# A change to a kernel

A Trainium2 kernel in raw Bass. Each change is traced through the code before it is run; then its result is given, and at the end why.

## The inputs

From the reference program:

~~~python
D_MODEL = 1024
BATCH = 1
SEQ = 512
DEPTH = 1
HEAD_DIM = 64
A_HEADS = D_MODEL // (2 * HEAD_DIM)
A_KV_HEADS = max(1, A_HEADS // 4)
A_WINDOW = 128
B_HEADS = D_MODEL // (2 * HEAD_DIM)
B_PATTERNS = ((128, 1), (512, 4), (2048, 16))
BLOCK = 128
ROPE_THETA = 10000.0
EPS = 1e-6
NEG = -1e30
A_WIDTH = A_HEADS * HEAD_DIM
A_KV_WIDTH = A_KV_HEADS * HEAD_DIM
B_WIDTH = B_HEADS * HEAD_DIM
MIX_WIDTH = A_WIDTH + B_WIDTH
IN_SPLITS = (A_WIDTH, A_KV_WIDTH, A_KV_WIDTH, A_WIDTH, B_WIDTH, B_WIDTH, B_WIDTH, B_WIDTH)
IN_WIDTH = sum(IN_SPLITS)
DEPTH_2 = 2
GRID_W = 64
CTX_LEN = 256
D_CONV = 512
CONV_K = 31
D_SSD = 512
SSD_HEADDIM = 64
SSD_HEADS = D_SSD // SSD_HEADDIM
SSD_GROUPS = 2
SSD_STATE = 128
SSD_CONV_K = 5
SSD_CHUNK = 128
D_BC = SSD_GROUPS * SSD_STATE
D_XBC = D_SSD + 2 * D_BC
D_MIX = D_CONV + D_SSD
D_IN = 2 * D_CONV + D_SSD + D_XBC + 2 * SSD_HEADS
MOE_GROUPS = 4
MOE_PER_GROUP = 4
N_EXPERTS = MOE_GROUPS * MOE_PER_GROUP
MOE_TOPK = 2
EXPERT_FF = 256
def setup_inputs(seed=0):
    out = dict(first_inputs(seed))
    for name, value in second_inputs(seed + 1).items():
        if name != "x":
            out[name + "_2"] = value
    return out
def setup_inputs(seed=0):
    import zlib
    import numpy as np
    out = dict(_drawn_inputs(seed))
    spreads = {}
    factors = {'q_norm_a': 5.551,
     'k_norm_a': 6.275,
     'sinks_a': 8.0,
     'q_norm_b': 5.507,
     'k_norm_b': 5.838,
     'ctx_2': 3.477,
     'c_ctx_2': 3.358,
     'g_mix_2': 5.319,
     'g_ffn_2': 4.681,
     'conv_b_2': 5.504,
     'conv_ln_g_2': 8.0,
     'conv_ln_b_2': 8.0,
     'ssd_conv_b_2': 5.42,
     'd_skip_2': 200.0,
     'ssd_norm_g_2': 7.756,
     'b_router_group_2': 8.0,
     'b_router_expert_2': 8.0,
     'g_final_2': 22.812}
    for name, (base, spread) in spreads.items():
        noise = np.random.default_rng([zlib.crc32(name.encode()), seed]).standard_normal(out[name].shape)
        drawn = base * np.exp(spread * noise) if base else spread * noise
        out[name] = jnp.asarray(drawn.astype(out[name].dtype))
    for name, factor in factors.items():
        out[name] = (out[name] * factor).astype(out[name].dtype)
    return out
~~~

## The kernel

This version passes the check below. Parts that the changes do not touch are left out, as marked.

~~~python
import concourse.bass as bass
from concourse import mybir
from contextlib import ExitStack
F32 = mybir.dt.float32
ALU = mybir.AluOpType
ACT = mybir.ActivationFunctionType
AX = mybir.AxisListType
P = 128
D = 1024
KC = D // P
SEQ, CTX = 512, 256
NXT, NCT = SEQ // P, CTX // P
NT = NXT + NCT
TOK = SEQ + CTX
EPS, LN_EPS = 1e-6, 1e-5
HD = 64
AH = BH = 8
AKV = 2
SCALE = HD ** -0.5
NEG = -1e30
LAYERS = 2
GRID_W = 64
ROWS = SEQ // GRID_W
CK, SK = 31, 5
DC = DS = 512
SH = 8
NS_ = 128
# ... lines 28 to 43 stand in the diff
    def value(self):
        if self.loop is None:
            return self.count
        return self.loop.value(self.sem, self.count)
class Loop:
    def __init__(self, book, name, n):
        self.book, self.name, self.n = book, name, n
        self.i = None
        self.base = {}
        self.local = {}
        self.per = book.known.get(name, {}).get("per", {})
        self.carried = book.known.get(name, {}).get("carry", {})
        self.out = {}
    def value(self, sem, count):
        k = sem.name
        if self.i is None:
            return self.base[k] + (self.n - 1) * self.local.get(k, 0) + count
        return self.base[k] + count + self.i * self.per.get(k, 0)
    def prev(self, name):
        if name not in self.carried:
# ... lines 64 to 69 stand in the diff
    def __init__(self, loop, sem, count):
        self.loop, self.sem, self.count = loop, sem, count
    def value(self):
        return self.loop.value(self.sem, self.count)
class Book:
    def __init__(self, known):
# ... lines 76 to 94 stand in the diff
        if loop is None:
# ... lines 96 to 114 stand in the diff
    with ctx:
        def sem(name):
            return ctx.enter_context(nc.semaphore(name))
        pe = Lane(book, nc.tensor, sem("pe_done"))
        dve = Lane(book, nc.vector, sem("dve_done"))
        act = Lane(book, nc.scalar, sem("act_done"))
        pool = Lane(book, nc.gpsimd, sem("pool_done"))
        sp = nc.sync
        PE, DVE, ACTE, POOL = nc.tensor, nc.vector, nc.scalar, nc.gpsimd
        lanes = [pe, dve, act, pool]
        spl = Lane(book, nc.sync, sem("sync_done"))
        class loop_over:
            def __init__(self, name, n):
                self.loop = Loop(book, name, n)
            def __enter__(self):
                lp = self.loop
                for x in book.lanes:
                    lp.base[x.sem.name] = x.count
                self.cm = nc.Fori(0, lp.n)
                lp.i = self.cm.__enter__()
                book.loop = lp
                return lp
            def __exit__(self, *a):
                lp = self.loop
                self.cm.__exit__(*a)
                book.loop, lp.i = None, None
# ... lines 141 to 147 stand in the diff
        sb = ctx.enter_context(nc.sbuf_tensor("arena", [P, 53200], F32))
        top = [0]
        def place(n):
            at = top[0]
            top[0] += n
            return at
        def view(at, *dims):
            n = 1
            for d in dims:
                n *= d
            v = sb[:, at:at + n]
            if len(dims) == 2:
                v = v.rearrange("p (a b) -> p a b", b=dims[1])
            elif len(dims) == 3:
                v = v.rearrange("p (a b c) -> p a b c", b=dims[1], c=dims[2])
            return v
        NSLOT = 4
        SLOT = KC * 512
        ring_at = place(NSLOT * SLOT)
        resid = view(place(NT * D), NT, D)
        const = view(place(NCONST), NCONST)
        vec = view(place(5 * P), 5 * P)
        bc = view(place(NB), NB)
        mods = view(place(LAYERS * 48 * 2), LAYERS, 48, 2)
        router = view(place(LAYERS * KC * 20), LAYERS, KC, 20)
        gate_at = place(2 * D)
        gates = view(gate_at, 2, D)
        stat_at = place(1024)
        zone = top[0]
        ident = const[:, C_ID:C_ID + P]
        ones = const[:, C_ONE:C_ONE + P]
        psum = [ctx.enter_context(nc.psum_tensor(f"psum{n}", [P, 512], F32)) for n in range(8)]
        bank_free = [None] * 8
        turn = [0]
        def bank():
            n = turn[0] % 8
# ... lines 184 to 191 stand in the diff
            return sb[:, ring_at + n * SLOT:ring_at + n * SLOT + KC * width].rearrange("p (k n) -> p k n", n=width)
        def fetch(src, width):
            n = slot_turn[0] % NSLOT
# ... lines 195 to 203 stand in the diff
        def load(dst, src):
            nc.scalar.dma_start(dst, src).then_inc(s_small, 16)
            small[0] += 16
        load(const, ins["consts"])
        load(resid[:, 0:NXT, :], ins["x"][0].rearrange("(t p) d -> p t d", p=P))
        def load_rows(g, r, src, n):
            load(rows[r:r + n, g, :], src)
        load_rows(0, V_NG, ins["norm_gain"].rearrange("a (k n) -> (a k) n", n=P), 8)
        load_rows(0, V_C, ins["c_2"].rearrange("a (k n) -> (a k) n", n=P), 8)
        load_rows(0, V_CC, ins["c_ctx_2"].rearrange("(k n) -> k n", n=P), 8)
# ... lines 214 to 252 left out
        bank_free[b] = bank_free[b2] = mv
# ... lines 254 to 277 left out
        stats = view(stat_at + 16, 96)
        def rms_rows(tiles, width, src, scratch, at=0, eps=EPS):
            for t in tiles:
                act.need(act.last())
                act.mark(ACTE.activation(scratch, src(t), ACT.Square, accum_out=stats[:, at + t:at + t + 1]))
            a, z = at + tiles[0], at + tiles[-1] + 1
            dve.need(act.last())
            m = dve.mark(DVE.tensor_scalar(stats[:, a:z], stats[:, a:z], 1.0 / width, eps, ALU.mult, ALU.add))
            act.need(m)
            m = act.mark(ACTE.activation(stats[:, a:z], stats[:, a:z], ACT.Sqrt))
            dve.need(m)
            return dve.mark(DVE.reciprocal(stats[:, a:z], stats[:, a:z]))
# ... lines 290 to 328 left out
        hT = view(z, KC, SEQ); z += KC * SEQ
# ... lines 330 to 519 left out
            def value(u):
                k, par, t = units[u]
                kt_ = keys(k, t)
                pe.need(state["pT", u], state.get(("o", u - 2)) or lp.prev(f"o{(u - 2) % 16}"))
                o = psum[O_B[u % 2]][:, 0:HD]
                for j, kt in enumerate(kt_):
                    if k == 0:
                        v = vA[:, kt, bass.ts(i, 1), :].rearrange("p a b -> p (a b)")
                    else:
                        v = vB[:, kt, bass.ts(i, 1), par * HD:(par + 1) * HD].rearrange("p a b -> p (a b)")
                    x = PE.matmul(o, pT[u % NPB][:, j * P:(j + 1) * P], v, start=j == 0, stop=j == len(kt_) - 1)
                state["pv", u] = pe.mark(x)
                dve.need(state["pv", u], state["rec", u])
                g = mix[:, t, k * 512:(k + 1) * 512].rearrange("p (i n) -> p i n", n=P)[:, bass.ts(i, 1), par * HD:(par + 1) * HD]
                g = g.rearrange("p a b -> p (a b)")
                state["o", u] = dve.mark(DVE.scalar_tensor_tensor(g, o, st[:, u, 4:5], g, ALU.mult, ALU.mult))
# ... lines 536 to 552 left out
        def transposed(src, tiles, k_of, dst, dst_k, scale=None):
# ... lines 554 to 586 left out
        for l in range(LAYERS):
# ... lines 588 to 592 left out
            V_GM, V_GF, V_CB, V_LG, V_LB, V_SB, V_SN = vl, vl + 8, vl + 16, vl + 20, vl + 24, vl + 28, vl + 36
# ... lines 594 to 836 left out
            for ts, which in full:
                for t in ts:
# ... lines 839 to 843 left out
                    for d in range(2):
# ... lines 845 to 852 left out
                        for q in range(2):
# ... lines 854 to 861 left out
                            if d:
                                bb, _ = hold
# ... lines 864 to 918 left out
            mt = [q for ts, _ in full for q in ts]
# ... lines 920 to 930 left out
            prod = view(h_at, 4, 512)
            uses = [None] * 4
            for h in range(2):
                w, ready, s = fetch(ins["w_out_2"][l][:, h * 512:(h + 1) * 512], 512)
                pe.need(ready)
                for ts, which in full:
                    for t in ts:
                        b = bank()
                        for k in range(KC):
                            src = cy[:, k, t * P:(t + 1) * P] if k < 4 else syT[:, k - 4, t * P:(t + 1) * P]
                            i = PE.matmul(psum[b][:], src, w[:, k, :], start=k == 0, stop=k == KC - 1)
                        m = pe.mark(i)
                        u = t % 4
                        dve.need(m, uses[u])
                        m1 = dve.mark(DVE.tensor_tensor(prod[:, u, :], psum[b][:], gates[:, which, h * 512:(h + 1) * 512], ALU.mult))
                        bank_free[b] = m1
                        pool.need(m1)
                        r = resid[:, t, h * 512:(h + 1) * 512]
# ... lines 949 to 966 stand in the diff
                n = 1
                for x in dims:
                    n *= x
                v = view(q[0], *dims)
# ... lines 971 to 976 stand in the diff
            m = pe.mark(i)
            def v_op(inst):
                m = dve.mark(inst)
                dve.need(m)
                return m
# ... lines 982 to 988 stand in the diff
                v_op(DVE.tensor_scalar(free, oh[:, :, 0:1], -1.0, 1.0, ALU.mult, ALU.add))
                for j in range(1, n):
                    v_op(DVE.tensor_tensor(oh[:, :, j:j + 1], oh[:, :, j:j + 1], free, ALU.mult))
# ... lines 992 to 998 stand in the diff
            m = act.mark(ACTE.activation(dif, dif, ACT.Exp))
            dve.need(m)
            gp = tile(n_t, 1)
            v_op(DVE.tensor_reduce(gp.rearrange("p a b -> p (a b)"), dif, AX.X, ALU.add))
            el, pr = tile(n_t, 4), tile(n_t, 4)
            for g in range(NG):
                dst = el if g == 0 else pr
# ... lines 1006 to 1015 stand in the diff
            dve.need(m)
# ... lines 1017 to 1109 stand in the diff
        s_out = sem("out_stored")
        for t in range(NXT):
            m = dve.mark(DVE.scalar_tensor_tensor(yo[:, t, :], resid[:, t, :], stats[:, t:t + 1], bc[:, B_GF:B_GF + D], ALU.mult, ALU.mult))
            spl.need(m)
            sp.dma_start(out[0, t * P:(t + 1) * P, :], yo[:, t, :]).then_inc(s_out, 16)
        sp.wait_ge(s_out, 16 * NXT)
    return book.found
# ... lines 1117 to 1121 left out
def _constants():
# ... lines 1123 to 1127 left out
    c[:, C_LT:C_LT + P] = r < s
    c[:, C_GE:C_GE + P] = r >= s
    c[:, C_GT:C_GT + P] = r > s
    c[:, C_ONE:C_ONE + P] = 1.0
    dist = r - np.arange(2 * P)[None, :] + P
    c[:, C_MA:C_MA + 2 * P] = np.where((dist >= 0) & (dist <= P - 1), 0.0, NEG)
    dist = r - np.arange(4 * P)[None, :] + 3 * P
    count = ((dist >= 0) & (dist <= 128)) * 1 + ((dist >= 0) & (dist % 4 == 0)) * 1 + ((dist >= 0) & (dist % 16 == 0)) * 1
    c[:, C_MB:C_MB + 4 * P] = np.where(count > 0, np.log(np.maximum(count, 1)) / SCALE, NEG)
    half = HD // 2
# ... lines 1138 to 1144 stand in the diff
    import concourse.bacc as bacc
    from concourse.bass_utils import run_bass_kernel_spmd as run
    arrays = {n: np.ascontiguousarray(inputs[n]) for n in _NAMES}
    arrays["consts"] = _constants()
    known = {}
    for _ in range(2):
        nc = bacc.Bacc("TRN2", target_bir_lowering=False, num_devices=1)
        ins = {n: nc.dram_tensor("in_" + n, a.shape, mybir.dt.from_np(a.dtype), kind="ExternalInput").ap()
               for n, a in arrays.items()}
        out = nc.dram_tensor("out", (1, SEQ, D), F32, kind="ExternalOutput").ap()
# ... lines 1155 to 1157 left out
~~~

## The check

Each version is built for the chip and then run in the instruction-level simulator with its race detector on. The run must end, and the outputs must be finite and agree with the reference within bounds. A version can fail by a data race, a semaphore race, a deadlock, NaN or inf, wrong values, a read of memory that it has not written, or a refusal by the build. The simulator fills memory that was never written with NaN and refuses most reads of bytes that still belong to an earlier tile.

## Change 1, to the kernel above

~~~diff
--- before.py
+++ after.py
@@ -28,16 +28,20 @@
 DIN = 2576
 NG, NPG, NE = 4, 4, 16
 FF = 256
+BLOCKS = (2, 1)
 C_ID, C_LE, C_LT, C_GE, C_GT, C_ONE = (P * n for n in range(6))
 C_MA = 6 * P
 C_MB = C_MA + 2 * P
 C_CS = C_MB + 4 * P
-NCONST = C_CS + 4 * HD
+C_IO = C_CS + 4 * HD
+C_TOK = C_IO + 256
+NCONST = C_TOK + 2 * NT
 V_NG, V_C, V_CC = 0, 8, 16
 V_L = 24
 V_LN = 40
 B_QK, B_SK, B_DTB, B_AL, B_DS, B_BR, B_GF = 0, 256, 264, 296, 328, 344, 384
 NB = B_GF + D
+NEVER = -1 << 30
 class Mark:
     def __init__(self, sem, count, loop):
         self.sem, self.count, self.loop = sem, count, loop
@@ -64,6 +68,8 @@
             return None
         k, count = self.carried[name]
         return Prev(self, self.book.sems[k], count - self.per[k])
+    def ahead(self, lane, less):
+        return Mark(lane.sem, -less, self)
     def carry(self, name, mark):
         self.out[name] = (mark.sem.name, mark.count)
 class Prev:
@@ -76,19 +82,19 @@
         self.known, self.sems, self.loop, self.found = known, {}, None, {}
         self.lanes = []
 class Lane:
-    def __init__(self, book, eng, sem):
-        self.book, self.eng, self.sem, self.count = book, eng, sem, 0
+    def __init__(self, book, eng, sem, by=1):
+        self.book, self.eng, self.sem, self.by, self.count = book, eng, sem, by, 0
         self.seen = {}
         book.sems[sem.name] = sem
         book.lanes.append(self)
     def mark(self, inst):
-        inst.then_inc(self.sem, 1)
+        inst.then_inc(self.sem, self.by)
         loop = self.book.loop
         if loop is None:
-            self.count += 1
+            self.count += self.by
             return Mark(self.sem, self.count, None)
         k = self.sem.name
-        loop.local[k] = loop.local.get(k, 0) + 1
+        loop.local[k] = loop.local.get(k, 0) + self.by
         return Mark(self.sem, loop.local[k], loop)
     def last(self):
         loop = self.book.loop
@@ -96,19 +102,32 @@
             return Mark(self.sem, self.count, None)
         return Mark(self.sem, loop.local.get(self.sem.name, 0), loop)
     def need(self, *marks):
-        for m in marks:
+        best = {}
+        todo = list(marks)
+        while todo:
+            m = todo.pop(0)
             if m is None:
                 continue
             if isinstance(m, (list, tuple)):
-                self.need(*m)
+                todo = list(m) + todo
                 continue
-            v = m.value()
-            if isinstance(v, int):
-                if self.seen.get(m.sem.name, 0) >= v or v <= 0:
+            k = (m.sem.name, id(m.loop) if m.loop is not None and m.loop.i is not None else None)
+            size = m.count if k[1] else m.value()
+            if k not in best or best[k][0] < size:
+                best[k] = (size, m)
+        for (name, in_loop), (size, m) in best.items():
+            if in_loop:
+                if self.seen.get((name, in_loop), NEVER) >= size:
+                    continue
+                self.seen[name, in_loop] = size
+            else:
+                if self.seen.get(name, 0) >= size or size <= 0:
                     continue
                 if self.book.loop is None:
-                    self.seen[m.sem.name] = v
-            self.eng.wait_ge(m.sem, v)
+                    self.seen[name] = size
+            self.eng.wait_ge(m.sem, m.value())
+def stage(nc, name):
+    pass
 def program(nc, ins, out, known):
     book = Book(known)
     ctx = ExitStack()
@@ -141,7 +160,8 @@
                 for x in book.lanes:
                     x.count += lp.n * lp.local.get(x.sem.name, 0)
                 book.found[lp.name] = {"per": dict(lp.local), "carry": dict(lp.out)}
-        def phase():
+        def phase(name=""):
+            stage(nc, name)
             marks = [x.last() for x in lanes]
             for x in lanes:
                 x.need(*marks)
@@ -184,8 +204,7 @@
             turn[0] += 1
             pe.need(bank_free[n])
             return n
-        slot_full = [sem(f"slot_full{n}") for n in range(NSLOT)]
-        slot_count = [0] * NSLOT
+        slot_full = [Lane(book, None, sem(f"slot_full{n}"), 16) for n in range(NSLOT)]
         slot_free = [None] * NSLOT
         slot_turn = [0]
         def slot_view(n, width):
@@ -195,9 +214,13 @@
             slot_turn[0] += 1
             spl.need(slot_free[n])
             dst = slot_view(n, width)
-            sp.dma_start(dst, src.rearrange("(k p) n -> p k n", p=P)).then_inc(slot_full[n], 16)
-            slot_count[n] += 16
-            return dst, Mark(slot_full[n], slot_count[n], None), n
+            return dst, slot_full[n].mark(sp.dma_start(dst, src.rearrange("(k p) n -> p k n", p=P))), n
+        tok_dram = [nc.dram_tensor(f"tokens{l}", (SEQ if l == LAYERS - 1 else TOK, D), F32, kind="Internal").ap() for l in range(LAYERS)]
+        out_dram = [nc.dram_tensor(f"expert_out{l}", (NE * BLOCKS[l] * P, D), F32, kind="Internal").ap() for l in range(LAYERS)]
+        tok_stored = Lane(book, None, sem("tokens_stored"), 16)
+        gx_full = [Lane(book, None, sem(f"gathered{n}"), 16) for n in range(4)]
+        yg_full = [Lane(book, None, sem(f"collected{n}"), 16) for n in range(4)]
+        y_stored = [Lane(book, None, sem(f"expert_out_stored{n}"), 16) for n in range(2)]
         s_small = sem("small_loaded")
         rows = view(zone, 5, P)
         small = [0]
@@ -949,18 +972,61 @@
                         uses[u] = pool.mark(POOL.tensor_tensor(r, r, prod[:, u, :], ALU.add))
                 slot_free[s] = m
             phase()
+            NB_ = BLOCKS[l]
+            CAP = NB_ * P
+            n_t = len(mt)
             z = zone
             tT = view(z, KC, TOK); z += KC * TOK
-            acc = view(z, NT, D); acc_at = z; z += NT * D
-            hid = [view(z + n * 2 * TOK, 2, TOK) for n in range(2)]; z += 4 * TOK
-            silg = view(z, 2, 512); z += 1024
-            prod = view(z, 4, 512); z += 2048
-            lg_at = z; z += 2048
+            xm = view(z, NT, D); xm_at = z; z += NT * D
+            sb_rows = view(z, 4, D); z += 4 * D
+            lg_at = z; z += 3200
             assert z <= 53200, z
-            normed_features(full, tT, acc, lambda k, w: effs[:, 1, k, w:w + 1], lambda k, w: mods[:, l, 24 + k, w:w + 1])
-            phase()
+            w_gu = [sb[:, ring_at + 2 * u * SLOT:ring_at + (2 * u + 1) * SLOT].rearrange("p (k n) -> p k n", n=2 * FF) for u in range(2)]
+            w_dn = [sb[:, ring_at + (2 * u + 1) * SLOT:ring_at + (2 * u + 1) * SLOT + 2 * D].rearrange("p (k n) -> p k n", n=D) for u in range(2)]
+            def load_gu(e, u):
+                for j, name in enumerate(("w_gate_2", "w_up_2")):
+                    m = slot_full[2 * u].mark(sp.dma_start(w_gu[u][:, :, j * FF:(j + 1) * FF],
+                                                           ins[name][l][e, :, :].rearrange("e (k p) n -> p (e k) n", p=P)))
+                return m
+            def load_dn(e, u):
+                return slot_full[2 * u + 1].mark(sp.dma_start(w_dn[u], ins["w_down_2"][l][e, :, :].rearrange("e (k p) n -> p (e k) n", p=P)))
+            ready_gu, ready_dn = [None] * 2, [None] * 2
+            for n in range(NSLOT):
+                spl.need(slot_free[n])
+            for u in range(2):
+                ready_gu[u] = load_gu(slice(u, u + 1), u)
+                ready_dn[u] = load_dn(slice(u, u + 1), u)
+            for _, which in full:
+                for n, col in ((0, lambda k: effs[:, 1, k, which:which + 1]), (1, lambda k: mods[:, l, 24 + k, which:which + 1])):
+                    for h in range(2):
+                        b = bank()
+                        for k in range(4):
+                            i = PE.matmul(psum[b][:, k * P:(k + 1) * P], col(4 * h + k).to_broadcast([P, P]), ident, start=True, stop=True)
+                        m = pe.mark(i)
+                        act.need(m)
+                        m_rows = bank_free[b] = act.mark(ACTE.activation(sb_rows[:, 2 * which + n, h * 512:(h + 1) * 512], psum[b][:], ACT.Copy))
+            m = rms_rows(mt, D, lambda t: resid[:, t, :], xm[:, 0, :])
+            dve.need(m, m_rows)
+            ms = {}
+            for t in mt:
+                which = 0 if t < NXT else 1
+                m = dve.mark(DVE.scalar_tensor_tensor(xm[:, t, :], resid[:, t, :], stats[:, t:t + 1], sb_rows[:, 2 * which, :], ALU.mult, ALU.mult))
+                pool.need(m)
+                ms[t] = pool.mark(POOL.tensor_tensor(xm[:, t, :], xm[:, t, :], sb_rows[:, 2 * which + 1, :], ALU.add))
+                act.need(ms[t])
+                m_xd = tok_stored.mark(nc.scalar.dma_start(tok_dram[l][t * P:(t + 1) * P, :], xm[:, t, :]))
+            for k in range(KC):
+                for ts, which in full:
+                    b = bank()
+                    for j, t in enumerate(ts):
+                        pe.need(ms[t])
+                        i = PE.transpose(psum[b][:, j * P:(j + 1) * P], xm[:, t, k * P:(k + 1) * P], ident)
+                    m = pe.mark(i)
+                    o, n = tT[:, k, ts[0] * P:(ts[-1] + 1) * P], len(ts) * P
+                    x = (dve, act)[k % 2]
+                    x.need(m)
+                    bank_free[b] = x.mark(DVE.tensor_copy(o, psum[b][:, 0:n]) if k % 2 == 0 else ACTE.activation(o, psum[b][:, 0:n], ACT.Copy))
             gate_rows(40)
-            n_t = len(mt)
             lg = view(lg_at, n_t, 20)
             q = [lg_at + NT * 20]
             def tile(*dims):
@@ -971,6 +1037,7 @@
                 q[0] += n
                 return v
             b = bank()
+            pe.need(dve.last(), act.last())
             for t in mt:
                 for k in range(KC):
                     i = PE.matmul(psum[b][:, 20 * t:20 * t + 20], tT[:, k, t * P:(t + 1) * P], router[:, l, k, :], start=k == 0, stop=k == KC - 1)
@@ -982,7 +1049,7 @@
             dve.need(m)
             bank_free[b] = v_op(DVE.tensor_tensor(lg, psum[b][:, 0:20 * n_t].rearrange("p (t n) -> p t n", n=20),
                                                   bc[:, B_BR + 20 * l:B_BR + 20 * l + 20].unsqueeze(1).to_broadcast([P, n_t, 20]), ALU.add))
-            def first_max(src, n, name):
+            def first_max(src, n):
                 mx, oh, free = tile(n_t, 1), tile(n_t, n), tile(n_t, 1)
                 v_op(DVE.tensor_reduce(mx.rearrange("p a b -> p (a b)"), src, AX.X, ALU.max))
                 v_op(DVE.tensor_tensor(oh, src, mx.to_broadcast([P, n_t, n]), ALU.is_equal))
@@ -992,7 +1059,7 @@
                     if j < n - 1:
                         v_op(DVE.tensor_tensor(free, free, oh[:, :, j:j + 1], ALU.subtract))
                 return mx, oh
-            gm, gsel = first_max(lg[:, :, 0:4], 4, "g")
+            gm, gsel = first_max(lg[:, :, 0:4], 4)
             dif = tile(n_t, 4)
             m = v_op(DVE.tensor_tensor(dif, lg[:, :, 0:4], gm.to_broadcast([P, n_t, 4]), ALU.subtract))
             act.need(m)
@@ -1006,10 +1073,11 @@
                 v_op(DVE.tensor_tensor(dst, lg[:, :, 4 + 4 * g:8 + 4 * g], gsel[:, :, g:g + 1].to_broadcast([P, n_t, 4]), ALU.mult))
                 if g:
                     v_op(DVE.tensor_tensor(el, el, pr, ALU.add))
-            m1_, oh1 = first_max(el, 4, "1")
+            m1_, oh1 = first_max(el, 4)
             v_op(DVE.scalar_tensor_tensor(el, oh1, -1e30, el, ALU.mult, ALU.add))
-            m2_, oh2 = first_max(el, 4, "2")
-            e2, w1 = tile(n_t, 1), tile(n_t, 1)
+            m2_, oh2 = first_max(el, 4)
+            wt = tile(2, n_t)
+            w1, e2 = wt[:, 0, :].unsqueeze(2), wt[:, 1, :].unsqueeze(2)
             m = v_op(DVE.tensor_tensor(e2, m2_, m1_, ALU.subtract))
             act.need(m)
             m = act.mark(ACTE.activation(e2, e2, ACT.Exp))
@@ -1017,93 +1085,304 @@
             v_op(DVE.scalar_tensor_tensor(w1, e2, 1.0, gp, ALU.add, ALU.mult))
             v_op(DVE.reciprocal(w1, w1))
             v_op(DVE.tensor_tensor(e2, e2, w1, ALU.mult))
-            v_op(DVE.tensor_tensor(oh1, oh1, w1.to_broadcast([P, n_t, 4]), ALU.mult))
-            v_op(DVE.tensor_tensor(oh2, oh2, e2.to_broadcast([P, n_t, 4]), ALU.mult))
-            v_op(DVE.tensor_tensor(oh1, oh1, oh2, ALU.add))
-            cw = tile(NE, n_t)
-            for g in range(NG):
-                m_cw = v_op(DVE.tensor_tensor(cw[:, 4 * g:4 * g + 4, :].rearrange("p e t -> p t e"), oh1,
-                                              gsel[:, :, g:g + 1].to_broadcast([P, n_t, 4]), ALU.mult))
-            assert q[0] <= lg_at + 2048
-            m = dve.mark(DVE.memset(acc[:, 0:n_t, :], 0.0))
-            phase()
-            for n in range(NSLOT):
-                spl.need(slot_free[n])
-            with loop_over(f"experts{l}", NE // 2) as lp:
-                i = lp.i
+            ch = [tile(n_t, NE) for _ in range(2)]
+            for c, oh in enumerate((oh1, oh2)):
+                for g in range(NG):
+                    m = dve.mark(DVE.tensor_tensor(ch[c][:, :, 4 * g:4 * g + 4], oh, gsel[:, :, g:g + 1].to_broadcast([P, n_t, 4]), ALU.mult))
+            dve.need(m)
+            both, before, rank, tmp = tile(n_t, NE), tile(n_t + 1, NE), tile(n_t, NE), tile(n_t, NE)
+            v_op(DVE.tensor_tensor(both, ch[0], ch[1], ALU.add))
+            v_op(DVE.memset(before[:, 0, :], 0.0))
+            for t in range(n_t):
+                m = v_op(DVE.tensor_tensor(before[:, t + 1, :], before[:, t, :], both[:, t, :], ALU.add))
+            b = bank()
+            pe.need(m)
+            r_ps = psum[b][:, 0:NE * n_t].rearrange("p (t e) -> p t e", e=NE)
+            PE.matmul(r_ps, const[:, C_LT:C_LT + P], both, start=True, stop=False)
+            PE.matmul(r_ps, ones, before[:, 0:n_t, :], start=False, stop=True)
+            i = PE.matmul(psum[b][:, NE * n_t:NE * n_t + NE], ones, before[:, n_t, :], start=True, stop=True)
+            m = pe.mark(i)
+            dve.need(m)
+            v_op(DVE.tensor_copy(rank, r_ps))
+            most = tile(1)
+            bank_free[b] = v_op(DVE.tensor_reduce(most, psum[b][:, NE * n_t:NE * n_t + NE], AX.X, ALU.max))
+            most_i = view(stat_at + 700 + l, 1).bitcast(mybir.dt.int32)
+            m_most = v_op(DVE.tensor_copy(most_i, most))
+            place_i = tile(2, n_t).bitcast(mybir.dt.int32)
+            fits = tile(2, n_t)
+            rk, ei = tile(n_t), tile(n_t)
+            for c in range(2):
+                v_op(DVE.tensor_tensor(tmp, rank, ch[c], ALU.mult))
+                v_op(DVE.tensor_reduce(rk, tmp, AX.X, ALU.add))
+                v_op(DVE.tensor_tensor(tmp, ch[c], const[:, C_IO:C_IO + NE].unsqueeze(1).to_broadcast([P, n_t, NE]), ALU.mult))
+                v_op(DVE.tensor_reduce(ei, tmp, AX.X, ALU.add))
+                v_op(DVE.tensor_scalar(fits[:, c, :], rk, float(CAP), None, ALU.is_lt))
+                v_op(DVE.tensor_scalar(rk, rk, float(CAP - 1), None, ALU.min))
+                m_place = v_op(DVE.scalar_tensor_tensor(place_i[:, c, :], ei, float(CAP), rk, ALU.mult, ALU.add))
+            wfit = tile(2, n_t)
+            m_w = v_op(DVE.tensor_tensor(wfit, wt, fits, ALU.mult))
+            v_op(DVE.tensor_scalar(rank, rank, 1.0, None, ALU.add))
+            v_op(DVE.tensor_tensor(rank, rank, both, ALU.mult))
+            v_op(DVE.tensor_scalar(rank, rank, -1.0, None, ALU.add))
+            BF = mybir.dt.bfloat16
+            tokb = tile(NT).bitcast(BF)
+            v_op(DVE.tensor_copy(tokb, const[:, C_TOK:C_TOK + 2 * NT]))
+            hot = [tile(P).bitcast(BF) for _ in range(3)]
+            b = bank()
+            seen = [None] * 3
+            nh = 0
+            for e in range(NE):
+                for t in range(n_t):
+                    hv = hot[nh % 3][:, 0:CAP]
+                    dve.need(seen[nh % 3])
+                    m = dve.mark(DVE.tensor_scalar(hv, const[:, C_IO:C_IO + CAP], rank[:, t, e:e + 1], None, ALU.is_equal))
+                    pe.need(m)
+                    for k in range(NB_):
+                        o = (e * NB_ + k) * n_t + t
+                        i = PE.matmul(psum[b][:, 2 * o:2 * o + 2], hv[:, k * P:(k + 1) * P], tokb[:, 2 * t:2 * t + 2],
+                                      start=True, stop=True)
+                    seen[nh % 3] = pe.mark(i)
+                    nh += 1
+            dve.need(seen[(nh - 1) % 3])
+            tab = tile(NE * NB_, 2)
+            tabi = tile(NE * NB_).bitcast(mybir.dt.int32)
+            v_op(DVE.tensor_reduce(tab, psum[b][:, 0:2 * NE * NB_ * n_t].rearrange("p (e t j) -> p e j t", t=n_t, j=2), AX.X, ALU.add))
+            bank_free[b] = m
+            v_op(DVE.scalar_tensor_tensor(tabi, tab[:, :, 1], float(P), tab[:, :, 0], ALU.mult, ALU.add))
+            assert q[0] <= lg_at + 3200, q[0] - lg_at
+            act.need(m_xd)
+            phase("experts")
+            pool.need(m_xd)
+            bank_free[b] = None
+            z = xm_at
+            gx = [view(z + n * D, D) for n in range(2 * NB_)]; z += 4 * D
+            gxT = [view(z + n * D, KC, P) for n in range(2)]; z += 2 * D
+            z = xm_at + NT * D
+            yb = [view(z + n * D, D) for n in range(2)]; z += 2 * D
+            silg = [view(z + n * FF, FF) for n in range(2)]; z += 2 * FF
+            hidb = [view(z + n * FF, FF) for n in range(2)]; z += 2 * FF
+            hidT = [view(z + n * FF, 2, P) for n in range(2)]; z += 2 * FF
+            idx = view(z, 2 * NB_).bitcast(mybir.dt.int32); z += 2 * NB_
+            spare = view(z, 1); z += 1
+            pool.need(pool.mark(POOL.memset(spare, 0.0)))
+            assert z <= lg_at
+            use = {}
+            def pair_of_experts(lp, i, more):
+                def old(key):
+                    return use.get(key) or (lp.prev(key) if lp else None)
+                def slc(j):
+                    return bass.ts(j, 1) if lp else slice(j, j + 1)
+                gathered = {}
+                for u in range(2):
+                    for k in range(NB_):
+                        g = u * NB_ + k
+                        pool.need(old(f"turned{g}"))
+                        m = pool.mark(POOL.tensor_copy(idx[:, g:g + 1], tabi[:, slc(2 * NB_ * i + g)]))
+                        pool.need(m)
+                        pool.mark(POOL.tensor_tensor(spare, spare, spare, ALU.add))
+                        gathered[g] = gx_full[g].mark(nc.gpsimd.indirect_dma_start(
+                            out=gx[g], out_offset=None, in_=tok_dram[l][:, :],
+                            in_offset=bass.IndirectOffsetOnAxis(ap=idx[:, g:g + 1], axis=0)))
+                blocks = [(u, k) for u in range(2) for k in range(NB_)]
+                nb_ = [0]
+                def bk(*marks, n=1):
+                    got = [(nb_[0] + j) % 8 for j in range(n)]
+                    nb_[0] += n
+                    pe.need(*marks, *(old(f"bank{b}") for b in got))
+                    return got if n > 1 else got[0]
+                def turn(n):
+                    u, k = blocks[n]
+                    g, s = u * NB_ + k, n % 2
+                    bs = bk(gathered[g], n=2)
+                    for h in range(2):
+                        b = bs[h]
+                        for j in range(4):
+                            x = PE.transpose(psum[b][:, j * P:(j + 1) * P], gx[g][:, (4 * h + j) * P:(4 * h + j + 1) * P], ident)
+                        m = pe.mark(x)
+                        o = gxT[s][:, 4 * h:4 * h + 4, :].rearrange("p a b -> p (a b)")
+                        y = (dve, act)[h]
+                        y.need(m, old(f"gate{s}"))
+                        use[f"bank{b}"] = y.mark(DVE.tensor_copy(o, psum[b][:]) if h == 0 else ACTE.activation(o, psum[b][:], ACT.Copy))
+                        use[f"gxT{s}{h}"] = use[f"bank{b}"]
+                    use[f"turned{g}"] = m
+                def gate_up(n):
+                    u, k = blocks[n]
+                    s = n % 2
+                    b = bk(ready_gu[u], use[f"gxT{s}0"], use[f"gxT{s}1"])
+                    for c in range(KC):
+                        x = PE.matmul(psum[b][:], gxT[s][:, c, :], w_gu[u][:, c, :], start=c == 0, stop=c == KC - 1)
+                    m = pe.mark(x)
+                    use[f"gate{s}"] = m
+                    use[f"gu{u}"] = m
+                    act.need(m, old(f"hid{s}"))
+                    m = act.mark(ACTE.activation(silg[s], psum[b][:, 0:FF], ACT.Silu))
+                    dve.need(m, old(f"hT{s}"))
+                    m = dve.mark(DVE.tensor_tensor(hidb[s], silg[s], psum[b][:, FF:2 * FF], ALU.mult))
+                    use[f"bank{b}"] = use[f"hid{s}"] = m
+                def down(n):
+                    u, k = blocks[n]
+                    s = n % 2
+                    b = bk(use[f"hid{s}"])
+                    for c in range(2):
+                        x = PE.transpose(psum[b][:, c * P:(c + 1) * P], hidb[s][:, c * P:(c + 1) * P], ident)
+                    m = pe.mark(x)
+                    use[f"hT{s}"] = m
+                    dve.need(m, old(f"down{s}"))
+                    m = dve.mark(DVE.tensor_copy(hidT[s].rearrange("p a b -> p (a b)"), psum[b][:, 0:2 * P]))
+                    use[f"bank{b}"] = m
+                    b0, b1 = bk(m, ready_dn[u], n=2)
+                    for h, b in ((0, b0), (1, b1)):
+                        for c in range(2):
+                            x = PE.matmul(psum[b][:], hidT[s][:, c, :], w_dn[u][:, c, h * 512:(h + 1) * 512], start=c == 0, stop=c == 1)
+                    m = pe.mark(x)
+                    use[f"down{s}"] = m
+                    use[f"dn{u}"] = m
+                    act.need(m, old(f"stored{s}"))
+                    dve.need(m, old(f"stored{s}"))
+                    m0 = use[f"bank{b0}"] = act.mark(ACTE.activation(yb[s][:, 0:512], psum[b0][:], ACT.Copy))
+                    m1 = use[f"bank{b1}"] = dve.mark(DVE.tensor_copy(yb[s][:, 512:1024], psum[b1][:]))
+                    use[f"y{s}"] = (m0, m1)
+                def store(n):
+                    s = n % 2
+                    act.need(*use[f"y{s}"])
+                    dst = out_dram[l].rearrange("(b p) d -> b p d", p=P)[slc(2 * NB_ * i + n), :, :].rearrange("b p d -> (b p) d")
+                    use[f"stored{s}"] = y_stored[s].mark(nc.scalar.dma_start(dst, yb[s]))
+                nblk = len(blocks)
+                turn(0)
+                for n in range(nblk):
+                    gate_up(n)
+                    if n + 1 < nblk:
+                        turn(n + 1)
+                    down(n)
+                    store(n)
+                    u, k = blocks[n]
+                    if k == NB_ - 1 and more:
+                        e = slc(2 * i + 2 + u)
+                        spl.need(use[f"gu{u}"])
+                        r1 = load_gu(e, u)
+                        spl.need(use[f"dn{u}"])
+                        r2 = load_dn(e, u)
+                        use[f"next{u}"] = (r1, r2)
+                return use
+            for x in (pe, dve, act, pool):
+                x.need(dve.last(), pool.last())
+            NPAIR = NE // 2
+            with loop_over(f"experts{l}", NPAIR - 1) as lp:
+                ready_gu = [lp.ahead(slot_full[2 * u], 0) for u in range(2)]
+                ready_dn = [lp.ahead(slot_full[2 * u + 1], 0) for u in range(2)]
                 use = {}
-                for u in range(2):
-                    gu = sb[:, ring_at + 2 * u * SLOT:ring_at + (2 * u + 1) * SLOT].rearrange("p (g k n) -> p g k n", g=2, n=FF)
-                    dn = sb[:, ring_at + (2 * u + 1) * SLOT:ring_at + (2 * u + 1) * SLOT + 2 * D].rearrange("p (k n) -> p k n", n=D)
-                    spl.need(lp.prev(f"gu{u}"))
-                    for j, name in enumerate(("w_gate_2", "w_up_2")):
-                        sp.dma_start(gu[:, j, :, :], ins[name][l][bass.ts(i * 2 + u, 1), :, :].rearrange("e (k p) n -> p (e k) n", p=P)).then_inc(slot_full[2 * u], 16)
-                    spl.need(lp.prev(f"dn{u}"))
-                    sp.dma_start(dn, ins["w_down_2"][l][bass.ts(i * 2 + u, 1), :, :].rearrange("e (k p) n -> p (e k) n", p=P)).then_inc(slot_full[2 * u + 1], 16)
-                    pe.eng.wait_ge(slot_full[2 * u], i * 32 + (slot_count[2 * u] + 32))
-                    nb = [0]
-                    def bk(fam):
-                        key = (fam, u, nb[0])
-                        n = (0, 1, 2, 3)[nb[0] % 4] if fam == "gu" else 4 + nb[0] % 4
-                        nb[0] += 1
-                        pe.need(use.get(("bank", n)) or lp.prev(f"bank{n}"))
-                        return n
-                    for f in range(2):
-                        for ts, which in full:
-                            n = len(ts) * P
-                            c = slice(ts[0] * P, ts[0] * P + n)
-                            bg, bu = bk("gu"), bk("gu")
-                            for j, bj in ((0, bg), (1, bu)):
-                                for k in range(KC):
-                                    x = PE.matmul(psum[bj][:, 0:n], gu[:, j, k, f * P:(f + 1) * P], tT[:, k, c], start=k == 0, stop=k == KC - 1)
-                                m = pe.mark(x)
-                            w = f if which == 0 else f
-                            act.need(m, use.get(("sil", f)) or lp.prev(f"sil{f}"))
-                            ms = act.mark(ACTE.activation(silg[:, f, 0:n], psum[bg][:, 0:n], ACT.Silu))
-                            use["bank", bg] = ms
-                            dve.need(ms, m, use.get(("hid", u)) or lp.prev(f"hid{u}"))
-                            mh = dve.mark(DVE.tensor_tensor(hid[u][:, f, c], silg[:, f, 0:n], psum[bu][:, 0:n], ALU.mult))
-                            use["bank", bu] = mh
-                            use["sil", f] = mh
-                    lp.carry(f"gu{u}", pe.last())
-                    pe.eng.wait_ge(slot_full[2 * u + 1], i * 16 + (slot_count[2 * u + 1] + 16))
-                    pe.need(mh)
-                    nb[0] = 0
-                    for t in mt:
-                        for h in range(2):
-                            bd = bk("dn")
-                            for k in range(2):
-                                x = PE.matmul(psum[bd][:], hid[u][:, k, t * P:(t + 1) * P], dn[:, k, h * 512:(h + 1) * 512], start=k == 0, stop=k == 1)
-                            m = pe.mark(x)
-                            a = acc[:, t, h * 512:(h + 1) * 512]
-                            dve.need(m, use.get(("acc", t, h)) or lp.prev(f"acc{t}{h}"))
-                            wcol = cw[:, bass.ts(i * 2 + u, 1), t]
-                            use["acc", t, h] = dve.mark(DVE.scalar_tensor_tensor(a, psum[bd][:], wcol, a, ALU.mult, ALU.add))
-                            use["bank", bd] = use["acc", t, h]
-                    use["hid", u] = m
-                    lp.carry(f"hid{u}", m)
-                    lp.carry(f"dn{u}", m)
+                pair_of_experts(lp, lp.i, True)
                 for key, mk in use.items():
-                    if key[0] != "hid":
-                        lp.carry(key[0] + "".join(str(x) for x in key[1:]), mk)
-            for u in range(2):
-                slot_count[2 * u] += 32 * (NE // 2)
-                slot_count[2 * u + 1] += 16 * (NE // 2)
+                    if isinstance(mk, tuple):
+                        continue
+                    lp.carry(key, mk)
+                last_use = dict(use)
+            ready_gu = [slot_full[2 * u].last() for u in range(2)]
+            ready_dn = [slot_full[2 * u + 1].last() for u in range(2)]
+            use = last_use
+            pair_of_experts(None, NPAIR - 1, False)
             for n in range(8):
                 bank_free[n] = [dve.last(), act.last()]
             for n in range(NSLOT):
                 slot_free[n] = pe.last()
-            phase()
-            uses = [None] * 4
-            for h in range(2):
-                for ts, which in full:
-                    for t in ts:
-                        a = acc[:, t, h * 512:(h + 1) * 512]
-                        m1 = dve.mark(DVE.tensor_tensor(a, a, gates[:, which, h * 512:(h + 1) * 512], ALU.mult))
-                        pool.need(m1)
-                        r = resid[:, t, h * 512:(h + 1) * 512]
-                        pool.mark(POOL.tensor_tensor(r, r, a, ALU.add))
-            phase()
+            phase("combine")
+            pool.need(use["stored0"], use["stored1"])
+            z = xm_at
+            yg = [view(z + n * D, D) for n in range(4)]; z += 4 * D
+            free = [None] * 4
+            for n, t in enumerate(mt):
+                which = 0 if t < NXT else 1
+                got = []
+                for c in range(2):
+                    s = 2 * (n % 2) + c
+                    pool.need(free[s])
+                    got.append(yg_full[s].mark(nc.gpsimd.indirect_dma_start(
+                        out=yg[s], out_offset=None, in_=out_dram[l][:, :],
+                        in_offset=bass.IndirectOffsetOnAxis(ap=place_i[:, c, t:t + 1], axis=0))))
+                a, c_ = yg[2 * (n % 2)], yg[2 * (n % 2) + 1]
+                act.need(got[0])
+                m = act.mark(ACTE.activation(a, a, ACT.Copy, scale=wfit[:, 0, t:t + 1]))
+                dve.need(m, got[1])
+                m = dve.mark(DVE.scalar_tensor_tensor(a, c_, wfit[:, 1, t:t + 1], a, ALU.mult, ALU.add))
+                dve.need(m)
+                m = dve.mark(DVE.tensor_tensor(a, a, gates[:, which, :], ALU.mult))
+                dve.need(m)
+                m = dve.mark(DVE.tensor_tensor(resid[:, t, :], resid[:, t, :], a, ALU.add))
+                free[2 * (n % 2)] = free[2 * (n % 2) + 1] = m
+            phase("overflow")
+            for x in (pe, dve, act, pool, spl):
+                x.need(m_most)
+            busiest = nc.values_load(most_i[0:1, 0:1], min_val=0, max_val=TOK)
+            kept = [(x, x.sem, x.count, x.seen) for x in (pe, dve, act, pool, spl)]
+            spl.need(*slot_free)
+            with nc.If(busiest > CAP):
+                for x, nm in zip((pe, dve, act, pool, spl), ("pe", "dve", "act", "pool", "sync")):
+                    x.sem, x.count, x.seen = sem(f"overflow{l}_{nm}_done"), 0, {}
+                    book.sems[x.sem.name] = x.sem
+                o_full = [Lane(book, None, sem(f"overflow{l}_{nm}_full"), 16) for nm in ("gu", "down")]
+                for n in range(8):
+                    bank_free[n] = None
+                acc = view(xm_at, NT, D)
+                z = xm_at + NT * D
+                hidn = view(z, 2, 512); z += 1024
+                silo = view(z, 512); z += 512
+                cwl = view(z, NE, n_t); z += NE * NT
+                wl, tw = view(z, 2, n_t), view(z + 2 * NT, n_t, NE); z += 2 * NT + NE * NT
+                m = dve.mark(DVE.tensor_tensor(wl, wt, wfit, ALU.subtract))
+                dve.need(m)
+                ce = cwl.rearrange("p e t -> p t e")
+                m = dve.mark(DVE.tensor_tensor(ce, ch[0], wl[:, 0, :].unsqueeze(2).to_broadcast([P, n_t, NE]), ALU.mult))
+                m = dve.mark(DVE.tensor_tensor(tw, ch[1], wl[:, 1, :].unsqueeze(2).to_broadcast([P, n_t, NE]), ALU.mult))
+                dve.need(m)
+                m = dve.mark(DVE.tensor_tensor(ce, ce, tw, ALU.add))
+                m = dve.mark(DVE.memset(acc[:, 0:n_t, :], 0.0))
+                dve.need(m)
+                with loop_over(f"overflow{l}", NE) as lp:
+                    i = lp.i
+                    spl.need(lp.prev("down"))
+                    for j, name in enumerate(("w_gate_2", "w_up_2")):
+                        r1 = o_full[0].mark(sp.dma_start(w_gu[0][:, :, j * FF:(j + 1) * FF],
+                                                         ins[name][l][bass.ts(i, 1), :, :].rearrange("e (k p) n -> p (e k) n", p=P)))
+                    r2 = o_full[1].mark(sp.dma_start(w_dn[0], ins["w_down_2"][l][bass.ts(i, 1), :, :].rearrange("e (k p) n -> p (e k) n", p=P)))
+                    pe.need(lp.prev("acc"))
+                    pe.need(r1, r2)
+                    ma = lp.prev("acc")
+                    for ts, which in full:
+                        c, n = slice(ts[0] * P, (ts[-1] + 1) * P), len(ts) * P
+                        for f in range(2):
+                            pe.need(ma)
+                            for j in range(2):
+                                for k in range(KC):
+                                    x = PE.matmul(psum[j][:, 0:n], w_gu[0][:, k, j * FF + f * P:j * FF + (f + 1) * P], tT[:, k, c], start=k == 0, stop=k == KC - 1)
+                            m = pe.mark(x)
+                            act.need(m, ma)
+                            m = act.mark(ACTE.activation(silo[:, 0:n], psum[0][:, 0:n], ACT.Silu))
+                            dve.need(m, ma)
+                            ma = dve.mark(DVE.tensor_tensor(hidn[:, f, 0:n], silo[:, 0:n], psum[1][:, 0:n], ALU.mult))
+                        for j, t in enumerate(ts):
+                            for h in range(2):
+                                pe.need(ma)
+                                for k in range(2):
+                                    x = PE.matmul(psum[2][:], hidn[:, k, j * P:(j + 1) * P], w_dn[0][:, k, h * 512:(h + 1) * 512], start=k == 0, stop=k == 1)
+                                m = pe.mark(x)
+                                dve.need(m, ma)
+                                a = acc[:, t, h * 512:(h + 1) * 512]
+                                ma = dve.mark(DVE.scalar_tensor_tensor(a, psum[2][:], cwl[:, bass.ts(i, 1), t], a, ALU.mult, ALU.add))
+                    lp.carry("acc", ma)
+                    lp.carry("down", m)
+                dve.need(dve.last())
+                for t in mt:
+                    which = 0 if t < NXT else 1
+                    m = dve.mark(DVE.tensor_tensor(acc[:, t, :], acc[:, t, :], gates[:, which, :], ALU.mult))
+                    dve.need(m)
+                    m = dve.mark(DVE.tensor_tensor(resid[:, t, :], resid[:, t, :], acc[:, t, :], ALU.add))
+                phase("overflow end")
+                spl.need(pe.last())
+            for n in range(8):
+                bank_free[n] = None
+            for x, s_, c_, n_ in kept:
+                x.sem, x.count, x.seen = s_, c_, n_
+            assert all(x.last().value() == x.count for x in lanes)
         yo = view(zone, NXT, D)
         m = rms_rows(list(range(NXT)), D, lambda t: resid[:, t, :], yo[:, 0, :])
         dve.need(m)
@@ -1138,7 +1417,10 @@
     inv = np.float32(10000.0) ** (-np.arange(half, dtype=np.float32) / np.float32(half))
     ang = (np.arange(SEQ, dtype=np.float32)[:, None] * inv[None, :]).astype(np.float32)
     tab = np.concatenate([np.cos(ang), np.sin(ang)], axis=1).reshape(NXT, P, HD)
-    c[:, C_CS:] = tab.transpose(1, 0, 2).reshape(P, NXT * HD)
+    c[:, C_IO:C_IO + 256] = np.arange(256)
+    c[:, C_TOK:C_TOK + 2 * NT:2] = np.arange(P)[:, None]
+    c[:, C_TOK + 1:C_TOK + 2 * NT:2] = np.arange(NT)
+    c[:, C_CS:C_CS + NXT * HD] = tab.transpose(1, 0, 2).reshape(P, NXT * HD)
     return c
 def kernel(**inputs):
     import numpy as np
~~~

### Trace

1. Hunks in order.
- Constants: `BLOCKS`, `C_IO`, `C_TOK`, larger `NCONST`.
- `Loop.ahead`, `Lane.by`, a rewritten `need`, an empty `stage`.
- `slot_full` become lanes; DRAM `tok_dram` and `out_dram` and their semaphores are added.
- MoE front: zone layout, `w_gu`/`w_dn` preloads, `sb_rows`, `xm`, token stores, transposes into `tT`.
- Router: ranks, `place_i`, `fits`, one-hot matmuls into one bank, `tabi`.
- Expert loop over gathered blocks, 7 trips plus a peeled pair.
- Combine by gather, then a conditional overflow loop.
- `_constants` fills the new columns.

2. Space. Ring 16384, resid 6144, `NCONST` = 2048+12 = 2060, vec 640, bc 1408, mods 192, router 320, gates 2048, stats 1024: zone = 30220. Adding 6144+6144+4096+3200 gives 49804, below 53200. Scratch from `lg_at` in layer 0 is 120+198+192+400+1+36+12+6+384+64+32 = 1445, below 3200. Yb, silg, hidb, hidT, idx and spare take 3589 of 4096 words. Layout assertions of left-out phases shift by 268 words and cannot be checked here.

3. `need`. Can the best-of filter drop a wait? Marks of a live loop share base and stride, so counts compare directly; `Prev` also carries `count` and `loop`. Outside the loop `m.loop.i` is None and `value()` is an integer. A skipped in-loop wait has a larger one earlier in the same trip. The key uses `id(m.loop)`, so a freed Loop whose id comes back could suppress waits. `last_use` keeps `experts0` alive up to layer 1's expert loop, and overflow uses fresh `seen` dictionaries. What holds the attention loops is left out, so a small doubt stays.

4. Preloads. `spl.need(slot_free[n])` covers all four slots. Before the loop, `slot_full[0]` gains 32 and `slot_full[1]` 16. `ahead(...,0)` waits base + i*per: trip 0 waits base, trip 1 base+32, trip 6 base+192. Loads in trip i fetch experts 2i+2+u, so trip 6 loads 14 and 15. Each load waits on `gu{u}` or `dn{u}`, hence two generations never overlap on one semaphore. The peeled pair waits on `last()`, base+224.

5. Row broadcasts. A broadcast column as stationary against `ident` gives out[m,n]=col[n]. Four starts in one bank clear only bits, and the data stays. `dve.need(m, m_rows)` orders readers, with pool behind DVE. Scratch `xm[:,0,:]` is written by ScalarE and overwritten only after the statistics return.

6. Token stores. Six 16-increments share `tok_stored`, but the only wait is the final total, 96 then 160 cumulative. Only that full total is ever used; by the Trainium skill's DMA page, two DMAs in flight on one semaphore can fill each other's partial count. Gathers overwrite `xm` after `pool.need(m_xd)`. Does VectorE writing `gxT` over tiles 4 and 5 wait? Its copy waits on a transpose, which waits on a gather that pool issued after that wait; this is ordered.

7. Ranks. `C_LT` as stationary sums earlier partitions, and `before` adds earlier tiles. The third matmul starts at column 96 (layer 0) in the same bank after the accumulation has ended; `first_mm` clears bits and not data, per the Trainium skill's PSUM page. (rank+1)*both-1 gives -1 for unselected tokens. `hot` holds 256 bf16, enough for CAP 256. Columns reach 2*192 = 384. Partition and tile numbers are at most 127, exact in bf16. `tab` rearranges (e t j) as written, and `tabi` = 128*t+p. Empty slots give token 0, a valid row.

8. Suspicion: `bank_free[b] = m` after the table reduction names the last one-hot op, before the reduction. Can PE reuse the bank early? `phase("experts")` makes PE wait for `dve.last()`, which includes it.

9. Gathers. Index copy waits `turned{g}`, so the earlier gather has landed and been used. `pool.need(m)` precedes the spare add and the gather; since m counts past the prior spare add, the read-modify-write of `spare` is ordered too. Each g has its own semaphore.

10. Banks. Layer 0 uses 24 per pair, layer 1 uses 12; each trip restarts at bank 0. `old(f"bank{b}")` finds the latest user in the trip or the carried one, so the 12 do no harm. Gate bank is freed by the DVE product, after Silu. `gxT` waits `gate{s}`, `hidb` waits `hT{s}`, `hidT` waits `down{s}`, and `yb` waits `stored{s}` on both writers.

11. Store address: block 2*NB*i+n = (2i+u)*NB+k, matching `ei*CAP+rk`. In layer 0, `y_stored` gains 32 per trip, carried count 32-32 = 0, so trip 0 waits base. All 32 or 16 blocks are written, so the combine gather reads no unwritten row.

12. Combine. `pool.need(use["stored0"], use["stored1"])` waits final totals. Each `yg` slot has its own semaphore and is reissued after `free[s]`. The chain scale, add, gate, residual is waited at each step. Dropped assignments have weight 0 through `fits`.

13. Overflow. All five engines wait `m_most` before the register load. The branch uses new semaphores, so skipping it leaves old counts valid. `wl = wt - wfit` supplies exactly the dropped weights. In the loop `lp.prev("acc")` is base+count-per = base on trip 0; each PSUM reuse waits `ma`. Does `hidn` overwrite `yb` during its store? DVE waited on combine gathers issued after pool's stored wait, so no. The branch ends with `phase` and `spl.need(pe.last())`, so restored marks are safe.

14. Operands: GpSimd touches only SBUF and issues DMAs; VectorE instructions have at most one PSUM input. The new constants cover columns 1792 to 2059 and are written before the load.

15. Forecast: no fault found. The riskiest new access is the combine gather from `out_dram`, closed by the wait on both stored marks. Residual doubt rests on left-out layout, loop identity and builder limits on dynamic slices and the branch. A pass is expected.

Verdict before the run: it passes the check (chance of passing: 75 in 100).

### Result

The version passed the check.

## Why change 1 passed

A near version failed with a data race:

~~~text
RaceCondition: Single-core race (core 0)
WRITE(arena) without proper synchronization with prior op WRITE(arena) that updates slot_full1 to 288, but this WRITE only waited on slot_full1 >= 272. Both are SDMA packets (numbered per (queue, engine) ring, over the whole run, in the order their producers registered them): prior is packets on HWDGE queue of SP (qSPDynamicHW) engines 0,1,2,3,4,5,6,7,8,9,10,11,12,13,14,15 (#85 on engine 0); current is packets on HWDGE queue of SP (qSPDynamicHW) engines 0,1,2,3,4,5,6,7,8,9,10,11,12,13,14,15 (#89 on engine 0): same ring (engine 0), but no packet from #85 up to (not including) #89 carries DMB or [cut]
[cut]
~~~

From that version to this one (the hunks that bear on the fault; 10 others are left out):

~~~diff
--- before.py
+++ after.py
@@ -1299,6 +1311,9 @@
                 free[2 * (n % 2)] = free[2 * (n % 2) + 1] = m
             phase("overflow")
+            for x in (pe, dve, act, pool, spl):
+                x.need(m_most)
             busiest = nc.values_load(most_i[0:1, 0:1], min_val=0, max_val=TOK)
             kept = [(x, x.sem, x.count, x.seen) for x in (pe, dve, act, pool, spl)]
+            spl.need(*slot_free)
             with nc.If(busiest > CAP):
                 for x, nm in zip((pe, dve, act, pool, spl), ("pe", "dve", "act", "pool", "sync")):
@@ -1366,6 +1381,4 @@
             for n in range(8):
                 bank_free[n] = None
-            for n in range(NSLOT):
-                slot_free[n] = None
             for x, s_, c_, n_ in kept:
                 x.sem, x.count, x.seen = s_, c_, n_
~~~

The easiest place to break is the weight ring at the end of a layer. The printed code sets `slot_free[n] = pe.last()` after the peeled pair, and `fetch` relies on `spl.need(slot_free[n])`. `phase` cannot replace that wait: its loop runs over `lanes = [pe, dve, act, pool]`, which leaves `spl` out.

The near version ran `slot_free[n] = None` after the conditional, so the next layer's fetches lost their wait. Waits inside `nc.If(busiest > CAP)` do not help when the branch is skipped. Its message fits: an SP write to `arena` follows the write that raises `slot_full1` to 288, with only 272 waited for. Likely the pair is the last `w_down_2` load into slot 1 and a later fetch into that slot; the message does not name the source lines.

This version deletes that reset and adds `spl.need(*slot_free)` before `nc.If`, on the path both outcomes share. PE reached its last mark only after waiting for `ready_dn`, so the SP wait also covers the load's completion.

The deciding rule comes from the message and the Trainium skill's DMA page: sharing a queue does not order two DMAs' writes; a completion semaphore does.

On a chip. No chip run of this version is shown, and a pass in the simulator leaves that open.

The trace in hindsight. The forecast was right, but the deciding wait was never named. Step 4 closed the entry to the expert ring with `spl.need(slot_free[n])` and, with `last()`, the last loads. Step 13 dealt with the branch's exit through "`phase` and `spl.need(pe.last())`", which runs only when the branch is taken. It did not quote `spl.need(*slot_free)` or note that `phase` omits SP.

The recounts agree: zone 30220, end 49804, scratch 1445, 24 and 12 banks, 96 then 160 on `tok_stored`. 

The pass settles step 2's layout doubt, step 3's loop identity doubt for this build, and the builder doubts of step 15. Those doubts rested on left-out lines or guesses. Whether the test's data took the overflow branch is not shown.

To carry over. When a change puts a runtime conditional between the last use of a DMA-filled ring and its refill, check that the issuing queue waits for the last reader on the path where the branch is skipped. Check too whether the phase barrier includes that queue, and whether any free mark is reset to `None`.
